# A change to a kernel

A Trainium2 kernel in raw Bass. Each change is traced through the code before it is run; then its result is given, and at the end why.

## The inputs

From the reference program:

~~~python
D_MODEL = 1024
BATCH = 1
SEQ = 512
DEPTH = 1
GLA_HEADS = 4
GLA_DK = 128
GLA_DV = 256
GLA_GATE_RANK = 16
GLA_GATE_NORM = 16.0
GLA_CHUNK = 64
SWA_HEADS = 16
SWA_KV_HEADS = 4
SWA_HEAD_DIM = 64
SWA_WINDOW = 128
SWA_BLOCK = 128
ROPE_THETA = 500000.0
ROPE_DIM = SWA_HEAD_DIM // 4
PEER_HEADS = 8
PEER_NKEYS = 128
PEER_EXPERTS = PEER_NKEYS * PEER_NKEYS
PEER_QDIM = 256
PEER_TOPK = 16
PEER_TOKEN_BLOCK = 128
NORM_EPS = 1e-6
GLA_KW = GLA_HEADS * GLA_DK
GLA_VW = GLA_HEADS * GLA_DV
SWA_QW = SWA_HEADS * SWA_HEAD_DIM
SWA_KVW = SWA_KV_HEADS * SWA_HEAD_DIM
IN_SPLITS = (GLA_KW, GLA_KW, GLA_VW, GLA_VW, GLA_GATE_RANK, SWA_QW, SWA_KVW, SWA_KVW, D_MODEL, D_MODEL)
IN_WIDTH = sum(IN_SPLITS)
IN_SPLIT_POINTS = tuple(int(v) for v in np.cumsum(IN_SPLITS)[:-1])
N_HEADS_A = 8
HEAD_DIM_A = 64
ROPE_DIM_A = HEAD_DIM_A // 4
NOPE_DIM_A = HEAD_DIM_A - ROPE_DIM_A
KV_RANK = 128
IDX_HEADS = 8
IDX_DIM = 32
IDX_ROPE_DIM = IDX_DIM // 4
TOPK_MAX = 256
N_HEADS_B = 8
def setup_inputs(seed=0):
    out = dict(first_inputs(seed))
    for name, value in second_inputs(seed + 1).items():
        if name != "x":
            out[name + "_2"] = value
    return out
def setup_inputs(seed=0):
    import zlib
    import numpy as np
    out = dict(_drawn_inputs(seed))
    spreads = {}
    factors = {'norm_mix_g': 3.385,
     'b_gk': 3.519,
     'gla_norm_g': 6.246,
     'q_norm_g': 8.0,
     'k_norm_g': 8.0,
     'attn_sinks': 64.0,
     'norm_ffn_g': 8.0,
     'w_peer_q': 3.375,
     'peer_sub_keys': 3.372,
     'peer_u': 3.667,
     'peer_v': 3.343,
     'g_mix_2': 3.458,
     'g_kv_2': 28.946,
     'g_out_a_2': 64.0,
     'g_out_b_2': 64.0,
     'g_ffn_2': 37.198}
    for name, (base, spread) in spreads.items():
        noise = np.random.default_rng([zlib.crc32(name.encode()), seed]).standard_normal(out[name].shape)
        drawn = base * np.exp(spread * noise) if base else spread * noise
        out[name] = jnp.asarray(drawn.astype(out[name].dtype))
    for name, factor in factors.items():
        out[name] = (out[name] * factor).astype(out[name].dtype)
    return out
~~~

## The kernel

This version passes the check below. Parts that the changes do not touch are left out, as marked.

~~~python
from contextlib import ExitStack
import numpy as np
import concourse.bass as bass
from concourse import mybir
F32 = mybir.dt.float32
F32R = mybir.dt.float32r
I32 = mybir.dt.int32
U32 = mybir.dt.uint32
ALU = mybir.AluOpType
ACT = mybir.ActivationFunctionType
AX = mybir.AxisListType
T, D = 512, 1024
NB = T // 128
NC = D // 128
# ... lines 15 to 21 left out
UNIT = 2048
# ... lines 23 to 51 left out
class Tok:
    def __init__(self, sem=None, value=None):
        self.sem, self.value, self.used = sem, value, False
class Queue:
    def __init__(self, sem):
        self.sem, self.items, self.last, self.pending = sem, [], None, []
    def __call__(self, emit, *waits, chain=True):
        waits = [w for w in flat(waits) if w is not None]
        if chain and self.last is not None:
            waits.append(self.last)
        waits += self.pending
        self.pending = []
        for w in waits:
            w.used = True
        tok = Tok(self.sem)
        self.items.append((emit, waits, tok))
        self.last = tok
        return tok
    def number(self):
        n = 0
        for _, _, tok in self.items:
            if tok.sem is self.sem and tok.used:
                n += 1
                tok.value = n
    def play(self, eng):
        seen = {}
        for emit, waits, tok in self.items:
            need = {}
            for w in waits:
                k = id(w.sem)
                if w.value > need.get(k, (None, 0))[1]:
                    need[k] = (w.sem, w.value)
# ... lines 84 to 88 left out
            if tok.sem is not self.sem:
                ins.then_inc(tok.sem, 16)
            elif tok.used:
                ins.then_inc(self.sem, 1)
# ... lines 93 to 98 left out
def build(nc, inp, out, at, gbuf, hbuf, mod_d, dbg=None):
    with ExitStack() as ctx:
        def sem(name):
            return ctx.enter_context(nc.semaphore(name))
        ncst = sum(n for _, n in at.values())
        cst = ctx.enter_context(nc.sbuf_tensor("cst", [128, ncst], F32))
        Xt = ctx.enter_context(nc.sbuf_tensor("xres", [128, NB * D], F32))
        Hh = ctx.enter_context(nc.sbuf_tensor("ht_hi", [128, NC * T], F32R))
# ... lines 107 to 113 stand in the diff
        A = Queue(sem("s_act"))
        V = Queue(sem("s_dve"))
        G = Queue(sem("s_pool"))
        S = Queue(sem("s_sp"))
        engines = [P, A, V, G]
        def c(name):
            o, n = at[name]
            return cst[:, o:o + n]
        X = Xt[:, :].rearrange("p (b d) -> p b d", b=NB)
        HTh = Hh[:, :].rearrange("p (c t) -> p c t", c=NC)
        HTl = Hl[:, :].rearrange("p (c t) -> p c t", c=NC)
        ident = c("ident")
        one = c("one")
        dma_count = {}
        def dma(s, dst, src, *waits):
            dma_count[id(s)] = dma_count.get(id(s), 0) + 16
            tok = Tok(s, dma_count[id(s)])
            waits = [w for w in flat(waits) if w is not None]
            for w in waits:
                w.used = True
            S.items.append((lambda e: e.dma_start(dst, src), waits, tok))
            return tok
        def barrier(*more):
            toks = [e.last for e in engines if e.last is not None] + [m for m in flat(more)]
            for e in engines:
                e.pending = e.pending + toks
            return toks
# ... lines 141 to 146 stand in the diff
            b = bank_at[0] % 8
            bank_at[0] += 1
            free = bank_free[b]
            bank_free[b] = []
            return b, PSt[:, b * 512:(b + 1) * 512], free
        slot_sem = [sem(f"s_slot{i}") for i in range(R)]
# ... lines 153 to 163 left out
        def load(m):
            i = m % R
            view = ring[:, i * UNIT:(i + 1) * UNIT]
            toks = [dma(slot_sem[i], dst(view), src, slot_free[i] if k == 0 else [])
# ... lines 168 to 170 left out
        def split(m):
            n, _, raw = plan[m]
            i, view, tl = loaded[m]
# ... lines 174 to 186 left out
        def pump():
# ... lines 188 to 206 left out
        def evac_parts(hi, lo, src, *waits):
            t1 = A(lambda e: e.activation(hi, src, ACT.Copy), *waits, chain=False)
            t2 = V(lambda e: e.tensor_tensor(lo, src, hi.bitcast(F32), ALU.subtract), *waits, t1, chain=False)
            return [t1, t2]
        def wcols(w, a, n, o=0, width=None):
# ... lines 212 to 231 stand in the diff
            if evac_i[0] % 2:
                return A(lambda e: e.activation(dst, src, ACT.Copy), *waits, chain=False)
            return V(lambda e: e.tensor_copy(dst, src), *waits, chain=False)
        def rstd_of(ss, n, *waits):
            t = V(lambda e: e.tensor_scalar(ss, ss, 1.0 / n, EPS, ALU.mult, ALU.add), *waits)
            t = A(lambda e: e.activation(ss, ss, ACT.Sqrt), t)
            return V(lambda e: e.reciprocal(ss, ss), t)
        def transposes(src, dst, n, *waits, parted=False):
            toks = []
            for j0 in range(0, n, 4):
                k = min(4, n - j0)
                b, ps, free = bank()
                for j in range(j0, j0 + k):
                    t = P(lambda e, j=j, j0=j0, ps=ps: e.transpose(
                        ps[:, (j - j0) * 128:(j - j0 + 1) * 128], src(j), ident),
                        waits, free if j == j0 else [], chain=False)
                pv = ps[:, 0:k * 128].rearrange("p (k t) -> p k t", k=k)
                t = evac_parts(*dst(j0, k), pv, t) if parted else [evac(dst(j0, k), pv, t)]
                bank_free[b] = t
                toks += t
            return toks
        def matmuls(ps, pairs, *waits):
            n = len(pairs)
            for i, (l, r) in enumerate(pairs):
# ... lines 256 to 280 stand in the diff
        def cols_major(wv, n0, th, tw):
            b, ps, free = bank()
            t = matmuls(ps, [x for cc in range(NC) for x in three(
                wv[0][:, cc, n0:n0 + 128], wv[1][:, cc, n0:n0 + 128], HTh[:, cc, :], HTl[:, cc, :])], th, tw, free)
            return b, ps, t
        def rows_major(wv, n, blk, th, tw):
            b, ps, free = bank()
            tk = slice(blk * 128, (blk + 1) * 128)
# ... lines 289 to 293 left out
        def bc(ap, shape):
            return ap.broadcast_to(shape)
        def softmax_T(SS, H, L, PT, mrow, nrow, den, sink, es, logits, pt_free, fill):
            t_e, done = [], []
            def weights(g):
# ... lines 299 to 304 left out
                for h in range(4 * g, 4 * g + 4):
                    t2 = A(lambda e, h=h: e.activation(SS[:, h, :], SS[:, h, :], ACT.Exp, bias=nrow[:, h:h + 1],
                                                       accum_out=den[:, h:h + 1]), t, chain=False)
                if sink is not None:
                    t2 = A(lambda e: e.activation(es[:, hs], es[:, hs], ACT.Exp), t)
# ... lines 310 to 339 left out
        def rope(x1, x2, cs, sn, tmp, *waits):
            V(lambda e: e.tensor_tensor(tmp[0], x1, cs, ALU.mult), waits)
            V(lambda e: e.tensor_tensor(tmp[1], x2, sn, ALU.mult))
            V(lambda e: e.tensor_tensor(tmp[2], x2, cs, ALU.mult))
            V(lambda e: e.tensor_tensor(tmp[3], x1, sn, ALU.mult))
            V(lambda e: e.tensor_tensor(x1, tmp[0], tmp[1], ALU.subtract))
            return V(lambda e: e.tensor_tensor(x2, tmp[2], tmp[3], ALU.add))
        def log_sigmoid(z, t1, dst, *waits):
            t = A(lambda e: e.activation(t1, z, ACT.Abs), waits)
# ... lines 349 to 352 left out
        finish = []
        def dump(name, ap, *waits):
            if dbg is not None and name in dbg:
                shp = [s for s in ap.shape]
                o = nc.dram_tensor("dbg_" + name, shp, F32, kind="ExternalOutput").ap()
# ... lines 358 to 364 stand in the diff
                planned(UNIT, (lambda v: v, ut[u]))
# ... lines 366 to 390 left out
        plan_cols(inp["w_out_2"].rearrange("o a b -> (o a) b"), 0, 4, raw=True)
        plan_cols(inp["w_peer_q_2"].rearrange("o a b -> (o a) b"), 0, 4)
# ... lines 393 to 402 stand in the diff
            QT, KT, BT, A1, A2, A3, A4 = [heads(2048 * i) for i in range(7)]
            OA = at_(2048, 4096).rearrange("p (b n) -> p b n", b=NB)
            VV = at_(14336, 4096).rearrange("p (b n) -> p b n", b=NB)
            LA = at_(18432, 2048).rearrange("p (b n) -> p b n", b=NB)
            KE = at_(20480, 2048).rearrange("p (b n) -> p b n", b=NB)
# ... lines 408 to 474 left out
            t_ke = V(lambda e: e.tensor_tensor(A4, KT, A4, ALU.mult), t_e4)
# ... lines 476 to 505 left out
            for blk in range(NB):
# ... lines 507 to 527 left out
                for h in range(4):
                    A(lambda e, blk=blk, h=h: e.activation(
                        GL[:, 0:256], PSt[:, h * 512:h * 512 + 256], ACT.Square,
                        accum_out=ssg[:, blk * 4 + h:blk * 4 + h + 1]), t_o, t_ke, t_bt)
# ... lines 532 to 537 stand in the diff
                    t_on = V(lambda e, blk=blk, h=h: e.scalar_tensor_tensor(
                        out=OA[:, blk, h * 256:(h + 1) * 256], in0=OA[:, blk, h * 256:(h + 1) * 256],
                        scalar=ssg[:, blk * 4 + h:blk * 4 + h + 1], in1=gn, op0=ALU.mult, op1=ALU.mult),
# ... lines 541 to 562 stand in the diff
                at_(o + i, n) for i, n in ((0, 64), (64, 16), (80, 64), (144, 64), (208, 16), (224, 16), (240, 16),
                                           (256, 16), (272, 16))]
            SG = at_(o + 384, 1024).rearrange("p (j t) -> p j t", j=2)
            MA = X.rearrange("p b d -> p (b d)").rearrange("p (c t) -> p c t", c=NC)
# ... lines 567 to 591 left out
            def fill():
# ... lines 593 to 637 stand in the diff
            band = c("band")
            before, pt_free = None, None
            for n in range(NB):
                L = 128 if n == 0 else 256
                SSv = SQ[:, 0:16 * L].rearrange("p (h k) -> p h k", h=16)
                PT = TM[:, 0:16 * L].rearrange("p (k h q) -> p k h q", h=16, q=128)
# ... lines 644 to 659 left out
                t_pt, before = softmax_T(SSv, 16, L, PT, mrow, nrow, den, snk, es, logits, pt_free, fill)
# ... lines 661 to 673 left out
                pt_free = P.last
# ... lines 675 to 683 stand in the diff
            t_gate = [None] * NC
            for s in range(4):
                i, v, tw = take_cols()
                for j in range(2):
                    n = 2 * s + j
                    b, ps, t = cols_major(v, j * 128, th, tw)
                    t_gate[n] = A(lambda e, ps=ps, n=n: e.activation(GT[:, n, :], ps, ACT.Sigmoid), t, chain=False)
                    bank_free[b] = [t_gate[n]]
                part_free[i] = [P.last]
            for s in range(4):
                i, v, tw = take()
                w = cview(v, 256)
                for j in range(2):
                    n = 2 * s + j
                    b, ps, free = bank()
                    t = matmuls(ps, [(w[:, cc, j * 128:(j + 1) * 128], OBT[:, cc, :]) for cc in range(NC)], tw, free)
                    t = V(lambda e, n=n, ps=ps: e.tensor_tensor(GT[:, n, :], ps, GT[:, n, :], ALU.mult), t, t_gate[n])
# ... lines 701 to 708 stand in the diff
                for blk in range(NB):
                    b, ps, free = bank()
# ... lines 711 to 723 stand in the diff
            mw = [at_(o + 1024 * k, 1024).rearrange("p (c n) -> p c n", c=NC) for k in range(2)]
            tm = at_(o + 2048, 1024).rearrange("p (c n) -> p c n", c=NC)
# ... lines 726 to 765 left out
        t_ms = []
        def modulated(part, o, o_tmp, g_name, *waits):
            mod = at_(o, 2 * D)
            gb = at_(o_tmp, D)
            t_b = bcast(mod, mod_d[3072 * part:3072 * part + 2 * D], waits)
            t_g = bcast(gb, row(g_name), waits)
            gs = mod[:, D:2 * D]
            t = V(lambda e: e.scalar_tensor_tensor(out=gs, in0=gs, scalar=1.0, in1=gb, op0=ALU.add, op1=ALU.mult),
                  t_g, t_b)
            return mod[:, 0:D], gs, t
# ... lines 776 to 783 stand in the diff
            t_qp = []
            for s in range(nq // 2):
# ... lines 786 to 806 left out
            IX = [at_(o + 1536 + 128 * r, 128) for r in range(2)]
# ... lines 808 to 817 stand in the diff
            it16 = c("iota")[:, 0:16]
            iota = c("iota")
            t_h, t_g, t_w = {}, {}, {}
# ... lines 821 to 855 left out
            def top16(n, src, work, vals, idx, cost, *waits):
# ... lines 857 to 872 left out
            def choose():
                t_sc = [scores(tb) for tb in range(NB)]
                turned = None
                for tb in range(NB):
# ... lines 877 to 902 left out
                    t_ga = V(lambda e: e.tensor_tensor(GA, GA, bc(sm.unsqueeze(2), [128, 8, 16]), ALU.mult))
                    yield 8.0
                    b, ps, free = bank()
# ... lines 906 to 920 stand in the diff
                    return dma(s_gs[u % 2], gbuf[gs, :, u, :].rearrange("g p n -> p g n"),
                               GS[u % 2].rearrange("p (g j) t -> p g (j t)", j=4)[:, gs, :], evacuated[u])
                evacuated = {}
                for u in range(17):
                    for k in range(8):
                        if u > 0 and k % 2 == 0:
                            gs_free[(u - 1) % 2] = t_g[u - 1] = store(u - 1, k // 2)
# ... lines 928 to 944 stand in the diff
                            GS[u % 2][:, :, 4 * k:4 * k + 4].rearrange("p i t -> p t i"),
                            ps.rearrange("p (t i) -> p t i", t=4), ACT.Copy), t2, gs_free[u % 2], chain=False)
                        bank_free[b] = [t3]
# ... lines 948 to 954 stand in the diff
                    owed += cost
                    while owed >= spare:
                        owed -= spare
                        if at_u < NU:
# ... lines 959 to 964 stand in the diff
                t_gb[g % 3] = dma(s_gl[g % 3], GB[g % 3].rearrange("p b j t -> p (b j t)"),
                                  gbuf[g].rearrange("p b n -> p (b n)"), gb_free[g % 3], list(t_g.values()))
                t_hb[g % 2] = dma(s_hl[g % 2], HB[g % 2].rearrange("p j t -> p (j t)"), hbuf[g], hb_free[g % 2],
# ... lines 968 to 984 left out
            def weigh(u):
# ... lines 986 to 989 left out
                for j in range(2):
# ... lines 991 to 997 left out
                    t = evac_parts(Wp[u % 4][:, 0, j, :], Wp[u % 4][:, 1, j, :], hv, t, w_free[u % 4])
                    t_w[u] += t
# ... lines 1000 to 1005 stand in the diff
                for blk in range(NB):
                    for s in range(2):
                        b = 2 * blk + s
                        tk, sl = slice(blk * 128, (blk + 1) * 128), slice(s * 512, (s + 1) * 512)
# ... lines 1010 to 1054 stand in the diff
            IKP = at_(2560, 512).rearrange("p (b r n) -> p b r n", b=NB, r=4)
            RTMP = at_(3072, 1024)
# ... lines 1057 to 1059 left out
            IQT = at_(11520, 1024).rearrange("p (j t) -> p j t", j=2)
            IKT = at_(12544, 512)
            QAT = at_(13056, 2048).rearrange("p (j t) -> p j t", j=4)
            WUK = at_(15104, 512).rearrange("p (j r) -> p j r", j=4)
            WUV = at_(15616, 512)
            MIX = at_(16128, 4096).rearrange("p (b n) -> p b n", b=NB)
# ... lines 1066 to 1152 left out
            barrier(t_wuk, t_wuv)
# ... lines 1154 to 1156 left out
            for n in range(NB):
                L = 128 * (n + 1)
                SS = at_(0, 8 * L).rearrange("p (h k) -> p h k", h=8)
                PT = at_(4096, 8 * L).rearrange("p (k h q) -> p k h q", h=8, q=128)
# ... lines 1161 to 1223 left out
            bar = barrier()
            return M2, MIX, bar
        M2, MIX, bar = sparse(w2, th, bar)
        def forgetting(w2, th, M2, MIX, bar):
# ... lines 1228 to 1273 left out
            for n in range(NB):
                L = 128 * (n + 1)
                SS = at_(0, 8 * L).rearrange("p (h k) -> p h k", h=8)
                PT = at_(4096, 8 * L).rearrange("p (k h q) -> p k h q", h=8, q=128)
# ... lines 1278 to 1289 left out
                t_pt, before = softmax_T(SS, 8, L, PT, mrow, nrow, den, None, None, logits, pt_free, fill)
# ... lines 1291 to 1298 left out
            bar = barrier()
            return bar
        bar = forgetting(w2, th, M2, MIX, bar)
        def mixed(MIX, ga1, bar):
            go = at_(20224, D)
            ssm = at_(21248, 8)
            MT = at_(0, 4096).rearrange("p (c t) -> p c t", c=NC)
            TB = at_(4096, 1024).rearrange("p (k n) -> p k n", k=2)
            t_go = [bcast(go[:, 0:512], row("g_out_a_2"), bar), bcast(go[:, 512:1024], row("g_out_b_2"), bar)]
            for blk in range(NB):
                for s in range(2):
                    t = A(lambda e, blk=blk, s=s: e.activation(TB[:, 0, :], MIX[:, blk, 512 * s:512 * s + 512], ACT.Square,
                                                               accum_out=ssm[:, 2 * blk + s:2 * blk + s + 1]))
            t = rstd_of(ssm, 512, t)
            for blk in range(NB):
                for s in range(2):
                    mv = MIX[:, blk, 512 * s:512 * s + 512]
                    t_mx = V(lambda e, blk=blk, s=s, mv=mv: e.scalar_tensor_tensor(
                        out=mv, in0=mv, scalar=ssm[:, 2 * blk + s:2 * blk + s + 1], in1=go[:, 512 * s:512 * s + 512],
                        op0=ALU.mult, op1=ALU.mult), t, t_go, chain=False)
# ... lines 1319 to 1324 stand in the diff
                for blk in range(NB):
                    b, ps, free = bank()
                    t = matmuls(ps[:, 0:256], [(MT[:, cc, blk * 128:(blk + 1) * 128], w[:, cc, :]) for cc in range(NC)],
                                t_mt, tw, free)
                    xv = X[:, blk, s * 256:(s + 1) * 256]
                    m = blk % 2
# ... lines 1331 to 1360 stand in the diff
            q.number()
        block = ctx.enter_context(nc.Block())
        @block.sync
        def _(e):
            S.play(e)
            for w in finish:
                e.wait_ge(w.sem, w.value)
        @block.scalar
        def _(e):
            A.play(e)
        @block.vector
        def _(e):
            V.play(e)
        @block.tensor
        def _(e):
            P.play(e)
        @block.gpsimd
        def _(e):
# ... lines 1379 to 1405 left out
    inp = {k: nc.dram_tensor(f"in_{k}", v.shape, mybir.dt.from_np(v.dtype), kind="ExternalInput").ap()
           for k, v in sent.items()}
# ... lines 1408 to 1410 left out
    mod_d = nc.dram_tensor("mod_d", (6 * D,), F32, kind="Internal").ap()
# ... lines 1412 to 1420 left out
~~~

## The check

Each version is built for the chip and then run in the instruction-level simulator with its race detector on. The run must end, and the outputs must be finite and agree with the reference within bounds. A version can fail by a data race, a semaphore race, a deadlock, NaN or inf, wrong values, a read of memory that it has not written, or a refusal by the build. The simulator fills memory that was never written with NaN and refuses most reads of bytes that still belong to an earlier tile. The race detector takes semaphore waits and drains, with what follows from them, as order. Queue order serves between TensorE's matmuls and transposes, except in the row-tile case below; on another engine it does not order a compute instruction's write after an earlier compute instruction's read, whatever the distance. It also counts as data races, when nothing orders them, two engines on one PSUM bank and 32-partition quadrant, reads included; two matmuls from different row tiles of one tiling mode into one bank and quadrant; and two Pool instructions in which different Q7 cores both read or both write the same 16 partitions, the cores being counted from each operand's start partition. A wait on an engine's compute instruction covers its earlier compute instructions. Most reads of SBUF or PSUM bytes last written under another tensor's name are refused, padding included.

## Change 1, to the kernel above

~~~diff
--- before.py
+++ after.py
@@ -107,7 +107,9 @@
         Hl = ctx.enter_context(nc.sbuf_tensor("ht_lo", [128, NC * T], F32R))
         ring = ctx.enter_context(nc.sbuf_tensor("ring", [128, R * UNIT], F32))
         parts = ctx.enter_context(nc.sbuf_tensor("parts", [128, 2 * 2 * UNIT], F32R))
-        SCR = 26112
+        SCR = 26624
+        with nc.sbuf_tensor("scr_parts", [128, SCR], F32R) as scr_r:
+            pass
         scr = ctx.enter_context(nc.sbuf_tensor("scr", [128, SCR], F32))
         PSt = ctx.enter_context(nc.psum_tensor("ps", [128, 8 * 512], F32))
         P = Queue(sem("s_pe"))
@@ -141,6 +143,9 @@
         def at_(o, n):
             assert o + n <= SCR
             return scr[:, o:o + n]
+        def parts_at(o, n):
+            assert o + n <= SCR
+            return scr_r[:, o:o + n]
         bank_free = [[] for _ in range(8)]
         bank_at = [0]
         def bank():
@@ -212,20 +217,19 @@
             wd = width or n
             return (lambda v: v[:, 0:NC * wd].rearrange("p (c n) -> p c n", c=NC)[:, :, o:o + n],
                     w.rearrange("(c p) n -> p c n", p=128)[:, :, a:a + n])
+        s_x = [sem(f"s_x{b}") for b in range(NB)]
+        def load_x(*waits):
+            return [dma(s_x[b], X[:, b, :], inp["x"][0, b * 128:(b + 1) * 128, :], waits) for b in range(NB)]
+        t_x = load_x()
         s_cst = sem("s_cst")
         t_cst = dma(s_cst, cst[:, :], inp["cst"])
-        s_x = sem("s_x")
-        t_x = dma(s_x, X, inp["x"].rearrange("o (b p) d -> p (o b) d", p=128))
         small_n = [0]
         def small(dst, src, *waits):
             small_n[0] += 1
             return dma(sem(f"s_small{small_n[0]}"), dst, src, *waits)
         def bcast(dst, row, *waits):
             return small(dst, row.partition_broadcast(128), *waits)
-        V.pending += [t_cst]
-        A.pending += [t_cst]
         P.pending += [t_cst]
-        G.pending += [t_cst]
         evac_i = [0]
         def evac(dst, src, *waits):
             evac_i[0] += 1
@@ -256,25 +260,44 @@
                 t = P(lambda e, i=i, l=l, r=r: e.matmul(ps, l, r, start=(i == 0), stop=(i == n - 1)),
                       waits if i == 0 else [], chain=False)
             return t
-        def norm_T(gain, shift, o, *waits):
+        def norm_T(gain, shift, o, rows, t_gain, meanwhile=None):
             ss = at_(o, 4)
             hb = [at_(o + 4, D), at_(o + 4 + D, D)]
+            sq = at_(o + 4 + 2 * D, D)
+            for b in range(NB):
+                t = A(lambda e, b=b: e.activation(sq, X[:, b, :], ACT.Square, accum_out=ss[:, b:b + 1]), rows[b])
+            t_r = rstd_of(ss, D, t)
+            if meanwhile is not None:
+                meanwhile()
             tl = [None, None]
-            for b in range(NB):
-                t = A(lambda e, b=b: e.activation(hb[b % 2], X[:, b, :], ACT.Square, accum_out=ss[:, b:b + 1]), waits)
-            t = rstd_of(ss, D, t)
             done = []
+            def parted(b, turned):
+                for j0, k, ps, t in turned:
+                    bank_free[k] = evac_parts(HTh[:, j0:j0 + 4, b * 128:(b + 1) * 128],
+                                              HTl[:, j0:j0 + 4, b * 128:(b + 1) * 128],
+                                              ps.rearrange("p (k t) -> p k t", k=4), t)
+                    done.extend(bank_free[k])
+            before = None
             for b in range(NB):
                 h = hb[b % 2]
                 t = V(lambda e, b=b, h=h: e.scalar_tensor_tensor(
                     out=h, in0=X[:, b, :], scalar=ss[:, b:b + 1], in1=gain, op0=ALU.mult, op1=ALU.mult),
-                    waits, tl[b % 2])
+                    t_gain, t_r, tl[b % 2], chain=False)
                 if shift is not None:
                     t = V(lambda e, h=h: e.tensor_tensor(h, h, shift, ALU.add), t)
-                done += transposes(lambda j, h=h: h[:, j * 128:(j + 1) * 128],
-                                   lambda j0, k, b=b: (HTh[:, j0:j0 + k, b * 128:(b + 1) * 128],
-                                                       HTl[:, j0:j0 + k, b * 128:(b + 1) * 128]), NC, t, parted=True)
-                tl[b % 2] = P.last
+                turned = []
+                for j0 in (0, 4):
+                    k, ps, free = bank()
+                    for j in range(4):
+                        t2 = P(lambda e, j=j, j0=j0, ps=ps, h=h: e.transpose(
+                            ps[:, j * 128:(j + 1) * 128], h[:, (j0 + j) * 128:(j0 + j + 1) * 128], ident),
+                            t, free if j == 0 else [], chain=False)
+                    turned.append((j0, k, ps, t2))
+                tl[b % 2] = t2
+                if before is not None:
+                    parted(*before)
+                before = b, turned
+            parted(*before)
             return done
         def three(lh, ll, rh, rl):
             return [(lh, rh), (lh, rl), (ll, rh)]
@@ -358,7 +381,7 @@
                 s = sem("s_dbg_" + name)
                 finish.append(dma(s, o, ap, [e.last for e in engines], waits))
                 return True
-        OAT_O, OBT_O = SCR - 4096, SCR - 8192
+        OAT_O, OBT_O = 22016, 17920
         w1, w2 = inp["w_in"], inp["w_in_2"]
         def plan_experts(ut, vt):
             def up_unit(u):
@@ -393,10 +416,10 @@
         plan_experts(inp["peer_u_2"], inp["peer_v_2"])
         def row(name):
             return inp[name] if len(inp[name].shape) == 1 else inp[name].rearrange("o d -> (o d)")
+        t_g = bcast(at_(0, D), row("norm_mix_g"))
         def gla():
             gain = at_(0, D)
-            t_g = bcast(gain, row("norm_mix_g"))
-            th = norm_T(gain, None, D, t_x, t_g)
+            th = norm_T(gain, None, D, t_x, t_g, meanwhile=pump)
             bar = barrier()
             def heads(o):
                 return at_(o, 2048).rearrange("p (h t) -> p h t", h=4)
@@ -532,6 +555,7 @@
                     t = A(lambda e, blk=blk, h=h: e.activation(
                         OA[:, blk, h * 256:(h + 1) * 256], PSt[:, h * 512:h * 512 + 256], ACT.Copy))
                     bank_free[h] = [t]
+            t_scan = P.last
             t_r = rstd_of(ssg, 256, t)
             for blk in range(NB):
                 for h in range(4):
@@ -541,22 +565,21 @@
                         t_gn, t_r, chain=False)
             for blk in range(NB):
                 V(lambda e, blk=blk: e.tensor_tensor(OA[:, blk, :], OA[:, blk, :], X[:, blk, :], ALU.mult), t_on, t_sg)
-            barrier()
             OAT = at_(OAT_O, 4096).rearrange("p (c t) -> p c t", c=NC)
-            for blk in range(NB):
-                transposes(lambda j, blk=blk: OA[:, blk, j * 128:(j + 1) * 128],
-                           lambda j0, k, blk=blk: OAT[:, j0:j0 + k, blk * 128:(blk + 1) * 128], NC)
-            bar = barrier()
-            dump("oat", OAT)
-            return w1, th, OAT, bar
-        w1, th, OAT, bar = gla()
+            t_oa = V.last
+            def turn():
+                for blk in range(NB):
+                    transposes(lambda j, blk=blk: OA[:, blk, j * 128:(j + 1) * 128],
+                               lambda j0, k, blk=blk: OAT[:, j0:j0 + k, blk * 128:(blk + 1) * 128], NC, t_oa)
+            return th, OAT, [t_scan, A.last], turn
+        th, OAT, bar, turn_a = gla()
         def sliding(w1, th, OAT, bar):
-            SQ = at_(0, 4096)
+            SQ = at_(6144, 4096)
             SQb = SQ.rearrange("p (b n) -> p b n", b=NB)
-            QT2 = at_(4096, 4096).rearrange("p (j t) -> p j t", j=8)
-            TM = at_(8192, 4096)
+            QT2 = at_(0, 4096).rearrange("p (j t) -> p j t", j=8)
+            TM = at_(10240, 4096)
             KD = TM[:, 2048:4096].rearrange("p (b n) -> p b n", b=NB)
-            KT2 = at_(12288, 2048).rearrange("p (g t) -> p g t", g=4)
+            KT2 = at_(4096, 2048).rearrange("p (g t) -> p g t", g=4)
             SK = at_(14336, 2048).rearrange("p (b n) -> p b n", b=NB)
             o = 16384
             ssq, ssk, gq, gk, snk, mrow, nrow, den, es = [
@@ -593,45 +616,53 @@
                 next(rest, None)
             OBT = at_(OBT_O, 4096).rearrange("p (c t) -> p c t", c=NC)
             t_gq = [bcast(gq, row("q_norm_g"), bar), bcast(gk, row("k_norm_g"), bar), bcast(snk, row("attn_sinks"), bar)]
-            tp = []
+            cs = c("cos1").rearrange("p (b j) -> p b j", b=NB).unsqueeze(2)
+            sn = c("sin1").rearrange("p (b j) -> p b j", b=NB).unsqueeze(2)
+            def tidy(rows, ss, gain):
+                sq = TM[:, 0:1024]
+                hd = rows.rearrange("p b (h d) -> p b h d", h=4)
+                t = A(lambda e: e.activation(sq.rearrange("p (b n) -> p b n", b=NB), rows, ACT.Square), tp, V.last)
+                t = V(lambda e: e.tensor_reduce(ss, sq.rearrange("p (b h d) -> p b h d", b=NB, h=4), AX.X, ALU.add), t)
+                rstd_of(ss, 64)
+                V(lambda e: e.tensor_tensor(hd, hd, bc(ss.unsqueeze(3), [128, 4, 4, 64]), ALU.mult), t_gq)
+                V(lambda e: e.tensor_tensor(sq.rearrange("p (b h d) -> p b h d", b=NB, h=4), hd,
+                                            bc(sq2(gain), [128, 4, 4, 64]), ALU.mult))
+                tmp = [TM[:, 1024 + 128 * i:1152 + 128 * i].rearrange("p (b h j) -> p b h j", b=NB, h=4) for i in range(4)]
+                sh = sq.rearrange("p (b h d) -> p b h d", b=NB, h=4)
+                rope(sh[:, :, :, 0:8], sh[:, :, :, 8:16], bc(cs, [128, 4, 4, 8]), bc(sn, [128, 4, 4, 8]), tmp)
+                return V(lambda e: e.tensor_copy(rows, sq.rearrange("p (b n) -> p b n", b=NB)))
+            def sq2(gain):
+                return gain.unsqueeze(1).unsqueeze(1)
+            t_q = [None] * 4
+            ssq4 = ssq.rearrange("p (s b h) -> p s b h", s=4, b=NB)
+            ssk4 = ssk.rearrange("p (b h) -> p b h", b=NB)
+            KDv = KD.rearrange("p b (g r d) -> p b g r d", g=4, r=2)
+            def turn_q(s):
+                for blk in range(NB):
+                    transposes(lambda j, blk=blk: SQb[:, blk, (2 * s + j) * 128:(2 * s + j + 1) * 128],
+                               lambda j0, k, blk=blk: QT2[:, 2 * s:2 * s + 2, blk * 128:(blk + 1) * 128], 2, t_q[s])
             for s in range(6):
                 i, v, tw = take_cols()
+                tp = []
                 for blk in range(NB):
                     b, ps, t = rows_major(v, 256, blk, th, tw)
                     dst = SQb[:, blk, s * 256:(s + 1) * 256] if s < 4 else SK[:, blk, (s - 4) * 256:(s - 3) * 256]
-                    t = evac(dst, ps[:, 0:256], t)
+                    t = evac(dst, ps[:, 0:256], t, bar)
                     bank_free[b] = [t]
                     tp.append(t)
                 part_free[i] = [P.last]
-            t = A(lambda e: e.activation(TM, SQ, ACT.Square), tp)
-            t = V(lambda e: e.tensor_reduce(ssq, TM.rearrange("p (g d) -> p g d", d=64), AX.X, ALU.add), t)
-            t = A(lambda e: e.activation(TM[:, 0:1024].rearrange("p (b n) -> p b n", b=NB), SK[:, :, 0:256], ACT.Square), t)
-            V(lambda e: e.tensor_reduce(ssk, TM[:, 0:1024].rearrange("p (g d) -> p g d", d=64), AX.X, ALU.add), t)
-            rstd_of(ssq, 64)
-            rstd_of(ssk, 64)
-            SQg = SQ.rearrange("p (g d) -> p g d", d=64)
-            V(lambda e: e.tensor_tensor(SQg, SQg, bc(ssq.unsqueeze(2), [128, 64, 64]), ALU.mult), t_gq)
-            V(lambda e: e.tensor_tensor(SQg, SQg, bc(gq.unsqueeze(1), [128, 64, 64]), ALU.mult))
-            SKg = SK[:, :, 0:256].rearrange("p b (g d) -> p b g d", d=64)
-            sskb = ssk.rearrange("p (b g) -> p b g", b=NB)
-            V(lambda e: e.tensor_tensor(SKg, SKg, bc(sskb.unsqueeze(3), [128, 4, 4, 64]), ALU.mult))
+                if s == 0:
+                    turn_a()
+                if s < 4:
+                    t_q[s] = tidy(SQb[:, :, s * 256:(s + 1) * 256], ssq4[:, s], gq)
+                if s == 4:
+                    tidy(SK[:, :, 0:256], ssk4, gk)
+                    SKg = SK[:, :, 0:256].rearrange("p b (g d) -> p b g d", d=64)
+                    for r in range(2):
+                        t_kdup = V(lambda e, r=r: e.tensor_copy(KDv[:, :, :, r, :], SKg))
+                if s >= 2:
+                    turn_q(s - 2)
             for blk in range(NB):
-                V(lambda e, blk=blk: e.tensor_tensor(SKg[:, blk], SKg[:, blk], bc(gk.unsqueeze(1), [128, 4, 64]), ALU.mult))
-            cs = c("cos1").rearrange("p (b j) -> p b j", b=NB)
-            sn = c("sin1").rearrange("p (b j) -> p b j", b=NB)
-            tmq = [TM[:, i * 512:(i + 1) * 512].rearrange("p (b h j) -> p b h j", b=NB, h=16) for i in range(4)]
-            SQh = SQ.rearrange("p (b h d) -> p b h d", b=NB, h=16)
-            t_rq = rope(SQh[:, :, :, 0:8], SQh[:, :, :, 8:16], bc(cs.unsqueeze(2), [128, 4, 16, 8]),
-                        bc(sn.unsqueeze(2), [128, 4, 16, 8]), tmq)
-            tmk = [TM[:, i * 128:(i + 1) * 128].rearrange("p (b h j) -> p b h j", b=NB, h=4) for i in range(4)]
-            rope(SKg[:, :, :, 0:8], SKg[:, :, :, 8:16], bc(cs.unsqueeze(2), [128, 4, 4, 8]),
-                 bc(sn.unsqueeze(2), [128, 4, 4, 8]), tmk)
-            KDv = KD.rearrange("p b (g r d) -> p b g r d", g=4, r=2)
-            for r in range(2):
-                t_kdup = V(lambda e, r=r: e.tensor_copy(KDv[:, :, :, r, :], SKg))
-            for blk in range(NB):
-                transposes(lambda j, blk=blk: SQb[:, blk, j * 128:(j + 1) * 128],
-                           lambda j0, k, blk=blk: QT2[:, j0:j0 + k, blk * 128:(blk + 1) * 128], 8, t_rq)
                 transposes(lambda j, blk=blk: KD[:, blk, j * 128:(j + 1) * 128],
                            lambda j0, k, blk=blk: KT2[:, j0:j0 + k, blk * 128:(blk + 1) * 128], 4, t_kdup)
             barrier()
@@ -675,9 +706,9 @@
             for _ in rest:
                 pass
             barrier()
-            dump("obt", OBT)
-            return OBT, MA
-        OBT, MA = sliding(w1, th, OAT, bar)
+            t_gain = bcast(at_(12288, D), row("norm_ffn_g"), [e.last for e in engines])
+            return OBT, MA, t_gain
+        OBT, MA, t_gain = sliding(w1, th, OAT, bar)
         def join(w1, th, MA, OBT):
             GT = at_(0, 4096).rearrange("p (c t) -> p c t", c=NC)
             MT = at_(4096, 4096).rearrange("p (c t) -> p c t", c=NC)
@@ -701,8 +732,9 @@
                     bank_free[b] = [t]
                     V(lambda e, n=n: e.tensor_tensor(MT[:, n, :], MA[:, n, :], GT[:, n, :], ALU.add))
                 release(i, P.last)
-            t_x = dma(s_x, X, inp["x"].rearrange("o (b p) d -> p (o b) d", p=128), V.last)
+            t_x = load_x(V.last)
             t_m = V.last
+            rows = {}
             for s in range(4):
                 i, v, tw = take()
                 w = cview(v, 256)
@@ -711,13 +743,12 @@
                     t = matmuls(ps[:, 0:256], [(MT[:, cc, blk * 128:(blk + 1) * 128], w[:, cc, :]) for cc in range(NC)],
                                 t_m, tw, free)
                     xv = X[:, blk, s * 256:(s + 1) * 256]
-                    t = V(lambda e, xv=xv, ps=ps: e.tensor_tensor(xv, xv, ps[:, 0:256], ALU.add), t, t_x, chain=False)
+                    t = V(lambda e, xv=xv, ps=ps: e.tensor_tensor(xv, xv, ps[:, 0:256], ALU.add), t, t_x[blk], chain=False)
                     bank_free[b] = [t]
+                    rows[blk] = [t, t_m]
                 release(i, P.last)
-            bar = barrier()
-            dump("x1", X)
-            return bar
-        bar = join(w1, th, MA, OBT)
+            return rows
+        rows = join(w1, th, MA, OBT)
         s_mw, s_mb, s_md = [[sem(f"s_{n}{k}") for k in range(2)] for n in ("mw", "mb", "md")]
         def modulation(o, o_c, bar):
             ct = at_(o_c, 8)
@@ -776,8 +807,8 @@
         s_gs, s_hs, s_hl = [[sem(f"s_{n}{i}") for i in range(2)] for n in ("gs", "hs", "hl")]
         s_gl = [sem(f"s_gl{i}") for i in range(3)]
         NU = 64
-        def peer(gain, shift, gate_row, t_gain, keys, nq, aside):
-            th = norm_T(gain, shift, 0, t_gain)
+        def peer(gain, shift, gate_row, rows, t_gain, keys, nq, aside, later):
+            th = norm_T(gain, shift, 0 if nq == 16 else 5112, rows, t_gain)
             bar = barrier()
             QP = at_(0 if nq == 16 else 12288, nq * 512).rearrange("p (b j t) -> p b j t", b=NB, j=nq)
             SCS = [at_(2048 * r, 2048) for r in range(NB)]
@@ -808,10 +839,11 @@
             GA = at_(o + 1792, 128).rearrange("p (h k) -> p h k", h=8)
             sm = at_(o + 1920, 8)
             o += 2048
-            RT = [at_(o + 512 * r, 512) for r in range(3)]
-            WT = at_(o + 1536, 2048).rearrange("p (r j t) -> p r j t", r=2, j=2)
+            RT = at_(o, 1024).rearrange("p (r t) -> p r t", r=2)
+            RG = parts_at(o + 1024, 1024).rearrange("p (r t) -> p r t", r=2)
+            WT = at_(o + 2048, 2048).rearrange("p (r j t) -> p r j t", r=2, j=2)
             GS = [at_(4096 * r, 4096).rearrange("p (i t) -> p i t", t=32) for r in range(2)]
-            OH = [at_(8192 + 1024 * r, 1024).rearrange("p (q s n) -> p q s n", q=4, s=2) for r in range(8)]
+            OH = [parts_at(8192 + 2048 * r, 2048).rearrange("p (s q n) -> p s q n", s=4, q=4) for r in range(4)]
             GB = [at_(12288 + 2048 * r, 2048).rearrange("p (b j t) -> p b j t", b=16, j=4) for r in range(3)]
             HB = [at_(SCR - 4096 + 2048 * r, 2048).rearrange("p (j t) -> p j t", j=4) for r in range(2)]
             ik, kv, tk = keys()
@@ -906,15 +938,15 @@
                     for r, src in enumerate((IX[0], IX[1], GA.rearrange("p h k -> p (h k)"))):
                         turned = P(lambda e, r=r, src=src, ps=ps: e.transpose(ps[:, r * 128:(r + 1) * 128], src, ident),
                                    t_ix, t_ga, free, chain=False)
-                    for r in range(3):
-                        t = A(lambda e, r=r, ps=ps, tb=tb: e.activation(RT[r][:, tb * 128:(tb + 1) * 128],
-                                                                        ps[:, r * 128:(r + 1) * 128], ACT.Copy),
-                              turned, chain=False)
-                    bank_free[b] = [t]
+                    tk = slice(tb * 128, (tb + 1) * 128)
+                    t = A(lambda e, ps=ps, tk=tk: e.activation(
+                        RT[:, :, tk], ps[:, 0:256].rearrange("p (r t) -> p r t", r=2), ACT.Copy), turned, chain=False)
+                    t = evac_parts(RG[:, 0, tk], RG[:, 1, tk], ps[:, 256:384], turned)
+                    bank_free[b] = t + [A.last]
                     t_rt.append(t)
             def spread():
                 routed = [P.last, V.last, t_rt]
-                oh_free = [routed] * 8
+                oh_free = [routed] * 4
                 gs_free = [routed] * 2
                 def store(u, m):
                     gs = slice(8 * m, 8 * m + 8)
@@ -928,17 +960,18 @@
                         if u == 16:
                             yield 0
                             continue
-                        r = k % 8
-                        for q in range(4):
-                            tt = u * 32 + k * 4 + q
-                            V(lambda e, r=r, q=q, tt=tt: e.tensor_scalar(
-                                OH[r][:, q, 0, :], iota, RT[0][:, tt:tt + 1], RT[2][:, tt:tt + 1], ALU.is_equal, ALU.mult),
-                                oh_free[r] if q == 0 else None, chain=False)
-                            t = V(lambda e, r=r, q=q, tt=tt: e.tensor_scalar(
-                                OH[r][:, q, 1, :], iota, RT[1][:, tt:tt + 1], None, ALU.is_equal), chain=False)
+                        r = k % 4
+                        tk = slice(u * 32 + k * 4, u * 32 + k * 4 + 4)
+                        t = V(lambda e, r=r, tk=tk: e.tensor_tensor(
+                            OH[r][:, 0:2, :, :], bc(iota.unsqueeze(1).unsqueeze(1), [128, 2, 4, 128]),
+                            bc(RT[:, :, tk].unsqueeze(3), [128, 2, 4, 128]), ALU.is_equal), oh_free[r], chain=False)
+                        t = G(lambda e, r=r, tk=tk: e.tensor_tensor(
+                            OH[r][:, 2:4, :, :], bc(OH[r][:, 1:2, :, :].bitcast(F32), [128, 2, 4, 128]),
+                            bc(RG[:, :, tk].bitcast(F32).unsqueeze(3), [128, 2, 4, 128]), ALU.mult), t, chain=False)
                         b, ps, free = bank()
                         for q in range(4):
-                            t2 = matmuls(ps[:, q * 128:(q + 1) * 128], [(OH[r][:, q, 0, :], OH[r][:, q, 1, :])],
+                            t2 = matmuls(ps[:, q * 128:(q + 1) * 128],
+                                         [(OH[r][:, 0, q, :], OH[r][:, 2 + p, q, :]) for p in range(2)],
                                          t, free if q == 0 else [])
                         oh_free[r] = t2
                         t3 = A(lambda e, u=u, k=k, ps=ps: e.activation(
@@ -948,7 +981,7 @@
                         yield GROUP
                     evacuated[u] = t3
             spare = 8.0
-            GROUP = spare / 4.5
+            GROUP = spare / 4
             at_u, owed = 0, 0.0
             for work in (choose, spread):
                 for cost in work():
@@ -959,6 +992,8 @@
                             up(at_u)
                             at_u += 1
                             next(aside, None)
+                            if work is choose:
+                                next(aside, None)
             assert at_u < NU - 1
             gb_free, hb_free, t_gb, t_hb = [None] * 3, [None] * 2, [None] * 3, [None] * 2
             def fetch(g):
@@ -1000,6 +1035,7 @@
                 if u % 2:
                     hb_free[g % 2] = t_w[u]
             free8 = [bank_free[b] for b in range(8)]
+            t_y = [None] * 8
             def down(u):
                 i, (vh, vl), tw = take()
                 vh, vl = [x.rearrange("p (j n) -> p j n", j=2) for x in (vh, vl)]
@@ -1010,45 +1046,49 @@
                         pairs = [x for j in range(2) for x in three(
                             Wp[u % 4][:, 0, j, tk], Wp[u % 4][:, 1, j, tk], vh[:, j, sl], vl[:, j, sl])]
                         for k, (l, r) in enumerate(pairs):
-                            P(lambda e, b=b, k=k, l=l, r=r: e.matmul(
+                            t_y[b] = P(lambda e, b=b, k=k, l=l, r=r: e.matmul(
                                 PSt[:, b * 512:(b + 1) * 512], l, r, start=(u == 0 and k == 0),
                                 stop=(u == NU - 1 and k == 5), skip_group_check=True),
                                 [t_w[u], tw] if k == 0 else [], free8[b] if u == 0 and k == 0 else [], chain=False)
                 w_free[u % 4] = P.last
                 part_free[i] = [P.last]
             gate = at_(0, D)
-            t_gate = bcast(gate, gate_row, bar) if gate_row is not None else None
+            t_gate = bcast(gate, gate_row, bar, list(t_g.values())) if gate_row is not None else None
             weigh(0)
             for u in range(NU):
                 if u + 1 < NU:
                     weigh(u + 1)
                 down(u)
-            t_y = P.last
+                if u == 8:
+                    after = later()
+            rows = [[] for _ in range(NB)]
             for blk in range(NB):
                 for s in range(2):
                     b = 2 * blk + s
                     ps = PSt[:, b * 512:(b + 1) * 512]
                     xv = X[:, blk, s * 512:(s + 1) * 512]
-                    if gate_row is not None:
-                        ps = at_(1024 + 512 * b, 512)
-                        t = V(lambda e, b=b, s=s, ps=ps: e.tensor_tensor(
-                            ps, PSt[:, b * 512:(b + 1) * 512], gate[:, s * 512:(s + 1) * 512], ALU.mult), t_y, t_gate,
-                            list(t_g.values()))
-                    t = V(lambda e, xv=xv, ps=ps: e.tensor_tensor(xv, xv, ps, ALU.add), t_y)
-                    bank_free[b] = [t]
-            return barrier()
-        gain = at_(4096, D)
-        t_g = bcast(gain, row("norm_ffn_g"), bar)
+                    if gate_row is None:
+                        t = V(lambda e, xv=xv, ps=ps: e.tensor_tensor(xv, xv, ps, ALU.add), t_y[b], chain=False)
+                        bank_free[b] = [t]
+                    else:
+                        y = at_(1024 + 512 * b, 512)
+                        t = V(lambda e, ps=ps, s=s, y=y: e.tensor_tensor(y, ps, gate[:, s * 512:(s + 1) * 512], ALU.mult),
+                              t_y[b], t_gate, chain=False)
+                        bank_free[b] = [t]
+                        t = G(lambda e, xv=xv, y=y: e.tensor_tensor(xv, xv, y, ALU.add), t, chain=False)
+                    rows[blk].append(t)
+            return rows, after
         def keys1():
             i, v, tw = take()
             return i, (lambda j: v[:, j * 128:(j + 1) * 128]), tw
-        bar = peer(gain, None, None, t_g, keys1, 16, modulation(SCR - 4096, 18312, bar))
-        dump("x2", X)
-        sh1, gs1, t_mod = modulated(0, SCR - 3072, 4096, "g_mix_2", bar, t_ms)
+        def modulation1():
+            return modulated(0, 4096, 6144, "g_mix_2", P.last, A.last, V.last, t_ms)
+        rows, (sh1, gs1, t_mod) = peer(at_(12288, D), None, None, rows, t_gain, keys1, 16,
+                                       modulation(SCR - 4096, 18312, [e.last for e in engines]), modulation1)
+        th = norm_T(gs1, sh1, 0, rows, t_mod)
+        bar = barrier()
         ga1 = at_(SCR - 1024, D)
         t_ga1 = bcast(ga1, mod_d[2 * D:3 * D], bar, t_ms)
-        th = norm_T(gs1, sh1, 0, t_mod)
-        bar = barrier()
         def sparse(w2, th, bar):
             QA = at_(0, 2048).rearrange("p (b n) -> p b n", b=NB)
             KRP = at_(2048, 512).rearrange("p (b n) -> p b n", b=NB)
@@ -1319,6 +1359,8 @@
                 t_mt = transposes(lambda j, blk=blk: MIX[:, blk, j * 128:(j + 1) * 128],
                                   lambda j0, k, blk=blk: MT[:, j0:j0 + k, blk * 128:(blk + 1) * 128], NC, t_mx)
             t_mt = [A.last, V.last]
+            after = modulated(1, 8320, 10368, "g_ffn_2", bar, t_ms)
+            rows = {}
             for s in range(4):
                 i, v, tw = take()
                 w = cview(v, 256)
@@ -1331,30 +1373,27 @@
                     t = V(lambda e, ps=ps, s=s, m=m: e.tensor_tensor(TB[:, m, 0:256], ps[:, 0:256], ga1[:, s * 256:(s + 1) * 256], ALU.mult), t, t_ga1)
                     V(lambda e, xv=xv, m=m: e.tensor_tensor(xv, xv, TB[:, m, 0:256], ALU.add))
                     bank_free[b] = [t]
+                    rows[blk] = [V.last]
                 release(i, P.last)
-            bar = barrier()
-            dump("x3", X)
-            return bar
-        bar = mixed(MIX, ga1, bar)
-        sh2, gs2, t_mod = modulated(1, 20480, 4096, "g_ffn_2", bar, t_ms)
+            return rows, after
+        rows, (sh2, gs2, t_mod) = mixed(MIX, ga1, bar)
         def keys2():
             kd = at_(8192, 256)
             t = G(lambda e: e.memset(kd, 0.0))
             t = [small(kd[64 * r:64 * r + 64, 128 * r:128 * r + 128], inp[f"peer_keys{r + 1}_2"], t) for r in range(2)]
             return None, (lambda j: kd), t
-        peer(gs2, sh2, mod_d[5 * D:6 * D], t_mod, keys2, 8, iter(()))
-        gf = at_(0, D)
-        ssf = at_(D, 4)
-        t_gf = bcast(gf, row("g_final_2"), barrier())
+        def final_gain():
+            return bcast(at_(8192, D), row("g_final_2"), P.last, V.last)
+        rows, t_gf = peer(gs2, sh2, mod_d[5 * D:6 * D], rows, t_mod, keys2, 8, iter(()), final_gain)
+        gf = at_(8192, D)
+        ssf = at_(9216, 4)
         for b in range(NB):
-            t = A(lambda e, b=b: e.activation(at_(2048, D), X[:, b, :], ACT.Square, accum_out=ssf[:, b:b + 1]))
+            t = A(lambda e, b=b: e.activation(at_(10240, D), X[:, b, :], ACT.Square, accum_out=ssf[:, b:b + 1]), rows[b])
         t = rstd_of(ssf, D, t)
         for b in range(NB):
-            V(lambda e, b=b: e.scalar_tensor_tensor(out=X[:, b, :], in0=X[:, b, :], scalar=ssf[:, b:b + 1], in1=gf,
-                                                    op0=ALU.mult, op1=ALU.mult), t, t_gf, chain=False)
-        s_out = sem("s_out")
-        t_out = dma(s_out, out.rearrange("o (b p) d -> p (o b) d", p=128), X, barrier())
-        finish.append(t_out)
+            t_n = V(lambda e, b=b: e.scalar_tensor_tensor(out=X[:, b, :], in0=X[:, b, :], scalar=ssf[:, b:b + 1], in1=gf,
+                                                          op0=ALU.mult, op1=ALU.mult), t, t_gf, chain=False)
+            finish.append(dma(sem(f"s_out{b}"), out[0, b * 128:(b + 1) * 128, :], X[:, b, :], t_n))
         for w in finish:
             w.used = True
         for q in engines:
~~~

### Trace

1. Hunks in order.
 - SCR goes 26112→26624. An F32R name `scr_parts` is allocated and closed before `scr`, and `parts_at` slices it.
 - X loads as four DMAs on `s_x[b]`. The `t_cst` pending stays only on P.
 - `norm_T` gets per-row waits, its own `sq` buffer, and evacuation one row late.
 - `OAT_O, OBT_O` are 22016 and 17920. The gain load moves out of `gla`; `gla` defers its transposes to `turn` and loses two barriers.
 - `sliding` is laid out anew and tidies q and k per 256 columns.
 - `join` returns `rows` in place of a barrier.
 - `peer`: RT/RG/WT, four `OH` slots, G in the one-hot product, fp32r pairs, per-bank `t_y`, a `later` callback, G adding into X.
 - `mixed` and the tail: early gains, four output DMAs.

2. Aliased name. `scr_parts` closes before `scr` opens, so both are taken to cover the same bytes; most reads under the wrong name would be refused. RG is written by `evac_parts(RG[:, 0, tk], RG[:, 1, tk], ...)` and read as `RG[:, :, tk].bitcast(F32)`: one name. OH planes 0–1 are written by V, planes 2–3 by G; P reads planes 0, 2, 3 and G reads plane 1, all through `parts_at`. OH spans 8192–16384. GB[0], GB[1] later reuse 12288–16384 under `scr`, filled by `fetch` before being read. The final gain at 8192 is likewise DMA-written under `scr` first, and `ssf` is written by `accum_out` before `rstd_of`. No printed cross-name read.

3. Space inside `scr`. The aside keeps `ct` at 18312, eight wide; with `sm` at o+1920 for eight, o = 16384 fits exactly (`sm` 18304–18312). After `o += 2048`: RT 18432–19456, RG 19456–20480, WT 20480–22528, HB 22528–26624. They meet without overlap. The scratch grows 2 KiB per partition; the total cannot be formed because R and the constant width are left out.

4. Removed `t_cst` waits. Do A, V or G read `cst` too early? The printed first work on A and V is Square, `rstd_of`, the gain product and `pump`, none shown reading `cst`. The first P instruction waits for it, the evacuations wait for P, and the barrier after `norm_T` carries that to every engine. The body of `pump` is left out.

5. `norm_T`. Does the delayed evacuation run out of banks? Row b takes two banks while row b−1 holds two, so at most four of eight are open, and each `bank_free[k]` is set before rotation returns. In `h`, row 2 waits `tl[0]`, the last transpose of row 0. The product has `chain=False` but waits `t_r`, which follows the A squares of all rows, so X is complete. Writes to HTh/HTl wait a transpose behind every earlier HT matmul on P. PSUM reads: V waits `t1` from A, so the two never share a bank at once. Closed.

6. End of `gla`. `turn_a` transposes OA (2048–6144) after s=0, waiting `t_oa = V.last`. The s=0 evacuations write SQ at 6144 and up, and wait `t_scan` and `A.last`. `A.last` is the Sqrt of `rstd_of`, which waits on V's chained first step, so earlier V reads are covered. Still running may be the V products that read `ssg`, `gn`, OA and X. OA is clear of SQ; X becomes MA only in `fill`, after a barrier. The places of `ssg` and `gn` are left out. If they lie in the OAT range, the OAT evacuations follow `t_oa` through P. Banks 0–3 get `bank_free[h] = [t]`; users of banks 4–7 in the scan are left out. These stay unresolved, with nothing printed against them.

7. QT2 at 0–4096 overlays OA. `turn_q(0)` runs at s=2; its evacuation waits a P transpose later than all of `turn_a`'s, so OA is read out. KT2 at 4096–6144 comes later still. s=2,3,4,5 give `turn_q` 0,1,2,3: all eight column groups are turned.

8. `tidy`. It uses TM 0–1024 for `sq`, 1024–1536 for the four `tmp`, and KD at 2048–4096: disjoint. Its Square waits `tp` (this s's evacuations) and `V.last`, so the previous copy-out from `sq` is done. The V operations chain. Shapes: `ssq4[:, s]` is [128,4,4], reduced from [4,4,64]; the cosine broadcasts [4,1,8] to [4,4,8]. The order norm, gain, rope, copy-back is the old one. For s=4, K is SK 0:256 and KD is duplicated after; V is s=5. `src(j)` is evaluated late, but `s` is a parameter of `turn_q` and `blk` a default, so the columns are right.

9. `join` to `peer`. The gain at 12288 is loaded after all engines' last instructions and lies beyond GT and MT. `norm_T(…, 0, …)` writes 0–3076 over GT, which V reads; A waits `rows`, a V token after those reads, and V's own write waits `t_r`. X reload waits `V.last`, behind the last MA read; `s_x[b]` goes 16 to 32 only after the waits on 16.

10. `spread`. r = k%4. V waits `oh_free[r]`, G waits V, P waits G. Thus V's and G's rewrites of a slot follow P's last reads, and P's read of plane 0 is covered through G's wait. The first use of each slot waits `t_rt`, both tokens of `evac_parts`, with RT's copy earlier on A. G therefore sees RG. Could G be illegal here? Operands are SBUF only, with three free dims (2,4,128); all start at partition 0, so each Q7 core keeps its own partitions. Closed.

11. Values in `spread`. Previously lhsT carried the gate; now rhs does, split into hi and lo by two matmuls. Equality of i and j still selects the same cell, so the product is unchanged to rounding. Four start/stop groups per bank run one after another; the Trainium skill's PSUM page says a first matmul clears bits, not data, so finished groups survive.

12. Pump count. GROUP is 2.0, 128 groups cost 256, so 32 steps against about 28 before. The assertion needs fewer than 63; the cost of `choose` is left out in part.

13. `later` at u=8. `modulation1` writes 4096–7168, where GS was. Its waits name P, A, V but not the stores. `weigh` works on GB from `fetch`, issued after S waited `list(t_g.values())`, so stores have landed before the `P.last` it waits on. Each `t_g[u]` holds only the fourth store, yet its count includes all increments of that semaphore. The DMA skill page requires the full count, and it is met. `final_gain` at 8192 waits `P.last`, behind every OH read.

14. Output of `peer`. `t_y[b]` is the last matmul in bank b, so V reads a bank P has left. In peer 2, V writes `y` at 1024–5120 after `t_gate`, which waits all stores; G adds into X after V; the final Square waits `rows`. `sh2` at 8320 overlaps `kd` (8192–8448), but `keys()` runs after `norm_T` and its barrier. TB's used part ends at 4864, below `ss` at 5112.

15. Waits name only tokens already made, so no cycle appears. The riskiest new access is the G product into OH, closed by `oh_free[r]` on V and `t` on G. Remaining doubt is in unseen lines of `gla` (step 6), the step count and total space. The forecast is a pass.

Verdict before the run: it passes the check (chance of passing: 77 in 100).

### Result

The version passed the check.

## Why change 1 passed

A near version read memory that it had not written, or went out of bounds:

~~~text
RuntimeError: Attempt to read data for sbuf tensor scr (id: 13) accessed memory that's potentially conflicting with
  - scr_parts (line 111, 
~~~

From that version to this one:

~~~diff
--- before.py
+++ after.py
@@ -840,5 +840,6 @@
             sm = at_(o + 1920, 8)
             o += 2048
-            RT = at_(o, 2048).rearrange("p (r t) -> p r t", r=4)
+            RT = at_(o, 1024).rearrange("p (r t) -> p r t", r=2)
+            RG = parts_at(o + 1024, 1024).rearrange("p (r t) -> p r t", r=2)
             WT = at_(o + 2048, 2048).rearrange("p (r j t) -> p r j t", r=2, j=2)
             GS = [at_(4096 * r, 4096).rearrange("p (i t) -> p i t", t=32) for r in range(2)]
@@ -940,7 +941,6 @@
                     tk = slice(tb * 128, (tb + 1) * 128)
                     t = A(lambda e, ps=ps, tk=tk: e.activation(
-                        RT[:, 0:2, tk], ps[:, 0:256].rearrange("p (r t) -> p r t", r=2), ACT.Copy), turned, chain=False)
-                    hi = parts_at(o + 1024, 512)[:, tk]
-                    t = evac_parts(hi, RT[:, 3, tk], ps[:, 256:384], turned)
+                        RT[:, :, tk], ps[:, 0:256].rearrange("p (r t) -> p r t", r=2), ACT.Copy), turned, chain=False)
+                    t = evac_parts(RG[:, 0, tk], RG[:, 1, tk], ps[:, 256:384], turned)
                     bank_free[b] = t + [A.last]
                     t_rt.append(t)
@@ -965,8 +965,8 @@
                         t = V(lambda e, r=r, tk=tk: e.tensor_tensor(
                             OH[r][:, 0:2, :, :], bc(iota.unsqueeze(1).unsqueeze(1), [128, 2, 4, 128]),
-                            bc(RT[:, 0:2, tk].unsqueeze(3), [128, 2, 4, 128]), ALU.is_equal), oh_free[r], chain=False)
+                            bc(RT[:, :, tk].unsqueeze(3), [128, 2, 4, 128]), ALU.is_equal), oh_free[r], chain=False)
                         t = G(lambda e, r=r, tk=tk: e.tensor_tensor(
                             OH[r][:, 2:4, :, :], bc(OH[r][:, 1:2, :, :].bitcast(F32), [128, 2, 4, 128]),
-                            bc(RT[:, 2:4, tk].unsqueeze(3), [128, 2, 4, 128]), ALU.mult), t, chain=False)
+                            bc(RG[:, :, tk].bitcast(F32).unsqueeze(3), [128, 2, 4, 128]), ALU.mult), t, chain=False)
                         b, ps, free = bank()
                         for q in range(4):
~~~

The near version broke at the gate, whose two halves it put through two names over the same bytes. In the near version `hi = parts_at(o + 1024, 512)[:, tk]` wrote plane 2 under `scr_parts`, while `RT[:, 3, tk]` took the low half under `scr`. The Pool product then read `RT[:, 2:4, tk]` under `scr`. The message reports a read of `scr` in conflict with `scr_parts`. It is cut off and names no instruction, but among the lines that differ only that read takes, under `scr`, bytes last written under `scr_parts`: its first plane.

The passing version writes both halves with `evac_parts(RG[:, 0, tk], RG[:, 1, tk], ps[:, 256:384], turned)` and reads `RG[:, :, tk].bitcast(F32)`. A bitcast changes the type and keeps the name `scr_parts`. RT now holds only the two index planes, written and read as `scr`. OH is reached only through `parts_at`, on all three engines.

The deciding rule is the check's own: most reads of bytes last written under another tensor's name are refused. The message shows it applied. It is a rule of the checker; what the near version would do on a chip is not run.

The trace in hindsight. One remark is false: step 8 calls norm, gain, rope, copy-back the old order, but the removed code worked in place on SQ and SK and had no copy-back; the result does not hang on it. Step 2 decided it: it follows RG and OH from writer to reader and finds one name for each, which is where the near version differed. Step 10 adds the order, `oh_free[r]` on V and `t` on G.

Step 3 inferred o = 16384, and steps 4, 6, 12 and 13 rested partly on left-out lines: the body of `pump`, the places of `ssg` and `gn`, the scan's other banks, the costs in `choose`, and `weigh`. The pass settles, for this check, the space total, the unseen scan lines of step 6 and the step count of step 12. It settles nothing about a chip.

To carry over. Where a change lays a second tensor name over a scratch area, check for each operand that every plane it reads was last written under the name it reads by, above all where one read spans planes with different writers.
